# A change to a kernel

A Trainium2 kernel in Tile for eight cores. Each change is traced through the code before it is run; then its result is given, and at the end why.

## The inputs

From the reference program:

~~~python
D_MODEL = 1024
BATCH = 1
SEQ = 1024
DEPTH = 1
N_HEADS = 8
N_KV_HEADS = 2
HEAD_DIM = 64
GQA_GROUP = N_HEADS // N_KV_HEADS
ATTN_DIM = N_HEADS * HEAD_DIM
KV_DIM = N_KV_HEADS * HEAD_DIM
WINDOW = 128
ATTN_BLOCK = 128
ROT_DIM = HEAD_DIM // 4
ROPE_THETA = 500000.0
CONV_DIM = D_MODEL // 2
CONV_WIDTH = 3
SPLIT_SIZES = (ATTN_DIM, KV_DIM, KV_DIM, CONV_DIM, CONV_DIM, CONV_DIM, D_MODEL, D_MODEL)
PROJ_WIDTH = sum(SPLIT_SIZES)
SPLIT_POINTS = tuple(int(v) for v in np.cumsum(SPLIT_SIZES)[:-1])
N_GROUPS = 4
EXPERTS_PER_GROUP = 8
N_EXPERTS = N_GROUPS * EXPERTS_PER_GROUP
TOP_K = 2
D_FF_EXPERT = D_MODEL // 4
MOE_BLOCK = 128
NORM_EPS = 1e-6
MASK_VALUE = -1e30
kernel_name = "hybrid_swa_shortconv_hiermoe_encoder"
_drawn_inputs = setup_float32
def setup_float32(seed: int = 0) -> dict:
    key = jax.random.key(0)
    ks = jax.random.split(key, 20)
    f32 = jnp.float32
    def nrm(k, shape, fan_in):
        return jax.random.normal(k, shape, f32) * (fan_in ** -0.5)
    def gain(k, shape):
        return 1.0 + 0.02 * jax.random.normal(k, shape, f32)
    return {
        "x": jax.random.normal(ks[0], (BATCH, SEQ, D_MODEL), f32),
        "norm1_g": gain(ks[1], (DEPTH, D_MODEL)),
        "w_in": nrm(ks[2], (DEPTH, D_MODEL, PROJ_WIDTH), D_MODEL),
        "q_norm_g": gain(ks[3], (DEPTH, HEAD_DIM)),
        "k_norm_g": gain(ks[4], (DEPTH, HEAD_DIM)),
        "attn_sink": 0.5 * jax.random.normal(ks[5], (DEPTH, N_HEADS), f32),
        "conv_w": nrm(ks[6], (DEPTH, CONV_WIDTH, CONV_DIM), CONV_WIDTH),
        "conv_b": 0.02 * jax.random.normal(ks[7], (DEPTH, CONV_DIM), f32),
        "w_attn_proj": nrm(ks[8], (DEPTH, ATTN_DIM, D_MODEL), ATTN_DIM),
        "w_conv_proj": nrm(ks[9], (DEPTH, CONV_DIM, D_MODEL), CONV_DIM),
        "w_out": nrm(ks[10], (DEPTH, D_MODEL, D_MODEL), D_MODEL),
        "norm2_g": gain(ks[11], (DEPTH, D_MODEL)),
        "w_router_group": nrm(ks[12], (DEPTH, D_MODEL, N_GROUPS), D_MODEL),
        "b_router_group": 0.01 * jax.random.normal(ks[13], (DEPTH, N_GROUPS), f32),
        "w_router_expert": nrm(ks[14], (DEPTH, D_MODEL, N_EXPERTS), D_MODEL),
        "b_router_expert": 0.01 * jax.random.normal(ks[15], (DEPTH, N_EXPERTS), f32),
        "w_gate_e": nrm(ks[16], (DEPTH, N_EXPERTS, D_MODEL, D_FF_EXPERT), D_MODEL),
        "w_up_e": nrm(ks[17], (DEPTH, N_EXPERTS, D_MODEL, D_FF_EXPERT), D_MODEL),
        "w_down_e": nrm(ks[18], (DEPTH, N_EXPERTS, D_FF_EXPERT, D_MODEL), D_FF_EXPERT),
    }
def setup_float32(seed=0):
    import zlib
    import numpy as np
    out = dict(_drawn_inputs(seed))
    spreads = {}
    factors = {'q_norm_g': 7.428,
     'k_norm_g': 8.0,
     'attn_sink': 8.0,
     'conv_b': 3.126,
     'b_router_group': 7.681,
     'b_router_expert': 5.079}
    for name, (base, spread) in spreads.items():
        noise = np.random.default_rng([zlib.crc32(name.encode()), seed]).standard_normal(out[name].shape)
        drawn = base * np.exp(spread * noise) if base else spread * noise
        out[name] = __import__('jax').numpy.asarray(drawn.astype(out[name].dtype))
    for name, factor in factors.items():
        out[name] = (out[name] * factor).astype(out[name].dtype)
    return out
def setup_inputs():
    return {k: jnp.asarray(v).astype(jnp.bfloat16) for k, v in setup_float32(0).items()}
~~~

## The kernel

This version passes the check below. Parts that the changes do not touch are left out, as marked.

~~~python
import numpy as np
import ml_dtypes
import concourse.bass as bass
from concourse import mybir
from concourse.libnrt import ArmIdentity
from concourse.kernels.custom_comms.operand import get_peer_info
BF = mybir.dt.bfloat16
F32 = mybir.dt.float32
U32 = mybir.dt.uint32
I32 = mybir.dt.int32
ACT = mybir.ActivationFunctionType
OP = mybir.AluOpType
AX = mybir.AxisListType
G8 = [list(range(8))]
CAP = 20
CMAIN = 16
CEX = CAP - CMAIN
NEG = -1.0e30
PIECES = ((0, 256), (256, 512), (512, 768), (768, 1024))
def input_shard_spec():
    return {}
def _tables():
    bf = ml_dtypes.bfloat16
    half = 8
    inv = (500000.0 ** (-np.arange(0, 16, 2, dtype=np.float32) / np.float32(16))).astype(np.float32)
    rope = np.zeros((8, 128, 2, 16), np.float32)
    mask = np.zeros((8, 128, 256), np.float32)
    i = np.arange(128)[:, None]
    j = np.arange(128)[None, :]
    edge = np.ones((8, 128, 2), np.float32)
    for c in range(8):
        pos = (c * 128 + np.arange(128)).astype(np.float32)
        ang = pos[:, None] * inv[None, :]
        co, si = np.cos(ang), np.sin(ang)
        rope[c, :, 0, :half] = co
        rope[c, :, 0, half:] = co
        rope[c, :, 1, :half] = -si
        rope[c, :, 1, half:] = si
        mask[c, :, 0:128] = np.where(j >= i, 0.0, NEG)
        mask[c, :, 128:256] = np.where(j <= i, 0.0, NEG)
        if c == 0:
            mask[c, :, 0:128] = NEG
            edge[c, :, 0] = 0.0
        if c == 7:
            mask[c, :, 128:256] = NEG
            edge[c, :, 1] = 0.0
    ident = np.broadcast_to(np.eye(128, dtype=np.float32), (8, 128, 128))
    upper = np.broadcast_to((i < j).astype(np.float32), (8, 128, 128))
    iota = np.broadcast_to(np.arange(32, dtype=np.float32), (8, 128, 32))
    slot = np.broadcast_to(np.arange(CAP, dtype=np.float32) - 128.0, (8, 128, CAP))
    cb = np.concatenate([mask, ident, upper, iota, slot, edge], axis=2).astype(bf)
    return rope.reshape(8, 128, 32), cb
def kernel(tc, ins, outs):
    nc = tc.nc
    x = ins["x"]
    w_in = ins["w_in"]
    out = outs[0]
    rope_np, cb_np = _tables()
    rope_d = nc.inline_tensor(rope_np, name="rope_tab")
    cb_d = nc.inline_tensor(cb_np, name="const_tab")
    CBW = cb_np.shape[2]
    pid = nc.sync.partition_id()
    with (
        tc.sbuf_pool(name="const", bufs=1) as cp,
        tc.sbuf_pool(name="wexp", bufs=1) as wp,
    ):
        cbt = cp.tile([128, CBW], BF, name="cbt")
        ropet = cp.tile([128, 2, 16], F32, name="ropet")
        x_own = cp.tile([128, 1024], BF, name="x_own")
        mask = cbt[:, 0:256]
        ident = cbt[:, 256:384]
        upper = cbt[:, 384:512]
        iota32 = cbt[:, 512:544]
        slots = cbt[:, 544:544 + CAP]
        edge = cbt[:, 544 + CAP:546 + CAP]
        rows = cp.tile([32, 128], BF, name="rows")
        vec = cp.tile([1, 136], BF, name="vec")
        vec2 = cp.tile([1, 40], BF, name="vec2")
        zz = cp.tile([128, 512], BF, name="zz")
        ones = cp.tile([1, 128], BF, name="ones")
        prm = cp.tile([128, 32], F32, name="prm")
        bc = cp.tile([128, 176], F32, name="bc")
        wr = cp.tile([128, 8, 40], BF, name="wr")
        wrg = cp.tile([128, 8, 40], BF, name="wrg")
        mhalf = cp.tile([128, 16], F32, name="mhalf")
        x1 = cp.tile([128, 1024], F32, name="x1")
        h2s = cp.tile([128, 1024], BF, name="h2s")
        ms2 = cp.tile([128, 2], F32, name="ms2")
        rs2 = cp.tile([128, 1], F32, name="rs2")
        L = cp.tile([128, 40], F32, name="L")
        onec = cp.tile([128, 1], BF, name="onec")
        wge, wue, wde = [], [], []
        chain = []
        def wload(out_, in_):
            d = nc.sync.dma_start(out=out_, in_=in_)
            if len(chain) >= 3:
                tc.add_manual_dep(d.ins, chain[-3].ins.name, mybir.DependencyInfo(mybir.DependencyClass.Sync, mybir.DependencyReason.DATA), reason="few loads in flight")
            chain.append(d)
        def load_expert(t, nm_, e):
            ge = nc.sync.snap(pid * 4 + e)
            wload(t[:], ins[nm_][0, bass.ds(ge, 1), :, :].rearrange("o (k p) n -> p (o k) n", p=128))
        for e in range(3):
            wge.append(wp.tile([128, 8, 256], BF, name=f"wge{e}"))
            wue.append(wp.tile([128, 8, 256], BF, name=f"wue{e}"))
        wap = wp.tile([128, 4, 1024], BF, name="wap")
        wcp = wp.tile([128, 4, 1024], BF, name="wcp")
        wout = wp.tile([128, 8, 1024], BF, name="wout")
        FA = [wp.tile([128, 8, hi - lo], BF, name=f"FA{lo}") for lo, hi in PIECES]
        PA = {ArmIdentity(k, n=128).logical: ArmIdentity(k, n=128).pa for k in range(128)}
        def incs(src, dst):
            return bin(get_peer_info(src, dst).peer_dma_mask).count("1")
        nc.gpsimd.memset(zz[:], 0.0)
# ... lines 113 to 117 left out
        act0 = cp.tile([128, 1], F32, name="act0")
        nc.scalar.activation(out=act0[:], in_=mhalf[:, 0:1], func=ACT.Tanh)
        with tc.sbuf_pool(name="pa", bufs=1) as ap, tc.psum_pool(name="ps", bufs=8) as pp:
            def bank(name, dtype=F32, n=512):
                return pp.tile([128, n], dtype, name=name, tag="bank")
            wq = ap.tile([128, 8, 512], BF, name="wq")
            wkv = ap.tile([128, 8, 256], BF, name="wkv")
            wcc = ap.tile([128, 8, 512], BF, name="wcc")
            wcx = ap.tile([128, 8, 512], BF, name="wcx")
            wcb = ap.tile([128, 8, 512], BF, name="wcb")
            wg4 = [ap.tile([128, 8, 512], BF, name=f"wg{n}") for n in range(4)]
            KV = [ap.tile([128, 640], BF, name=f"KV{b}") for b in range(3)]
            UE = [ap.tile([128, 4], F32, name=f"UE{b}") for b in range(2)]
            UR = [ap.tile([128, 4], F32, name=f"UR{b}") for b in range(2)]
# ... lines 132 to 140 left out
            def wload_cols(t, c0, n):
                src = w_in[0, :, c0:c0 + n].rearrange("(k p) n -> p k n", p=128)
                for kk in range(2):
                    wload(t[:, kk * 4:kk * 4 + 4, :], src[:, kk * 4:kk * 4 + 4, :])
            kvsrc = w_in[0, :, 512:768].rearrange("(k p) n -> p k n", p=128)
            nc.sync.dma_start(out=wkv[:, 0:4, :], in_=kvsrc[:, 0:4, :])
            nc.sync.dma_start(out=x_own[:], in_=x[0, bass.ds(pid * 128, 128), :])
            nc.sync.dma_start(out=cbt[:], in_=cb_d[bass.ds(pid, 1), :, :].rearrange("o p f -> (o p) f"))
            nc.sync.dma_start(out=ropet[:].rearrange("p a d -> p (a d)"), in_=rope_d[bass.ds(pid, 1), :, :].rearrange("o p f -> (o p) f"))
            nc.sync.dma_start(out=wkv[:, 4:8, :], in_=kvsrc[:, 4:8, :])
            wload_cols(wq, 0, 512)
            wload_cols(wcc, 1280, 512)
            wload_cols(wcx, 1792, 512)
            wload_cols(wcb, 768, 512)
            wload_cols(wg4[0], 2304, 512)
            wload_cols(wg4[1], 3328, 512)
# ... lines 157 to 174 left out
            def dummy(n):
                for _ in range(n):
                    nc.tensor.matmul(wm_ps[:], lhsT=zz[:, 0:128], rhs=zz[:], start=True, stop=True)
            dummy(9)
            hT = ap.tile([128, 8, 128], BF, name="hT")
            hL = ap.tile([128, 8, 128], BF, name="hL")
            junk = ap.tile([128, 1024], BF, name="junk")
            ms = ap.tile([128, 2], F32, name="ms")
            rs = ap.tile([128, 1], F32, name="rs")
            dg = ap.tile([128, 128], BF, name="dg")
            nc.scalar.activation(out=junk[:, 0:512], in_=x_own[:, 0:512], func=ACT.Square, scale=1.0 / 32, accum_out=ms[:, 0:1])
            nc.vector.scalar_tensor_tensor(out=junk[:, 512:1024], in0=x_own[:, 512:1024], scalar=1.0 / 1024, in1=x_own[:, 512:1024], op0=OP.mult, op1=OP.mult, accum_out=ms[:, 1:2])
            nc.vector.scalar_tensor_tensor(out=ms[:, 0:1], in0=ms[:, 0:1], scalar=1e-6, in1=ms[:, 1:2], op0=OP.add, op1=OP.add)
            nc.gpsimd.tensor_tensor(out=rs[:], in0=ms[:, 0:1], in1=mhalf[:, 0:1], op=OP.pow)
            nc.gpsimd.memset(FA[0][:], 0.0)
            pr_ps = bank("pr_ps", BF, 1024)
            nc.tensor.transpose(pr_ps[:, 0:32], rows[:], ident[0:32, 0:32])
            dummy(3)
            nc.vector.tensor_copy(out=prm[:], in_=pr_ps[:, 0:32])
# ... lines 194 to 202 left out
            nc.tensor.matmul(bc_ps[:, 0:136], lhsT=ones[:], rhs=vec[:], start=True, stop=True)
            nc.vector.tensor_tensor(out=hT[:, 0:4, :], in0=hps[0][:].rearrange("p (k t) -> p k t", k=4), in1=g1[:, 0:4].unsqueeze(2).to_broadcast([128, 4, 128]), op=OP.mult)
            for k in range(4, 8):
                nc.scalar.activation(out=hT[:, k, :], in_=hps[1][:, (k - 4) * 128:(k - 3) * 128], func=ACT.Copy, scale=g1[:, k:k + 1])
            for k in range(8):
                nc.vector.scalar_tensor_tensor(out=hL[:, k, :], in0=hps[k // 4][:, (k % 4) * 128:(k % 4 + 1) * 128], scalar=g1[:, k:k + 1], in1=hT[:, k, :], op0=OP.mult, op1=OP.subtract)
            nc.vector.tensor_copy(out=bc[:, 0:136], in_=bc_ps[:, 0:136])
            gq = bc[:, 0:64]
            gk = bc[:, 64:128]
            kgt = cp.tile([128, 64], F32, name="kgt")
            qtab = cp.tile([128, 2, 16], F32, name="qtab")
            nsink = cp.tile([128, 8], F32, name="nsink")
            nc.vector.tensor_scalar(kgt[:, 0:16], gk[:, 0:16], 8.0, None, OP.mult)
            nc.vector.scalar_tensor_tensor(out=kgt[:, 16:64], in0=gk[:, 16:64], scalar=8.0, in1=gq[:, 16:64], op0=OP.mult, op1=OP.mult)
            nc.vector.tensor_tensor(out=qtab[:, 0, :], in0=ropet[:, 0], in1=gq[:, 0:16], op=OP.mult)
            nc.vector.tensor_tensor(out=qtab[:, 1, 0:8], in0=ropet[:, 1, 0:8], in1=gq[:, 8:16], op=OP.mult)
            nc.vector.tensor_tensor(out=qtab[:, 1, 8:16], in0=ropet[:, 1, 8:16], in1=gq[:, 0:8], op=OP.mult)
            nc.vector.tensor_scalar(nsink[:], sink, -1.0, None, OP.mult)
            qhl = ap.tile([128, 8, 2, 64], BF, name="qhl")
            khl = ap.tile([128, 2, 2, 2, 64], BF, name="khl")
            kv_ps = bank("kv_ps")
            for k in range(8):
                nc.tensor.matmul(kv_ps[:, 0:256], lhsT=hT[:, k, :], rhs=wkv[:, k, :], start=(k == 0), stop=False)
            q_ps = bank("q_ps")
            for k in range(8):
                nc.tensor.matmul(q_ps[:], lhsT=hT[:, k, :], rhs=wq[:, k, :], start=(k == 0), stop=(k == 7))
                if k == 3:
                    for j in range(8):
                        nc.tensor.matmul(kv_ps[:, 0:128], lhsT=hL[:, j, :], rhs=wkv[:, j, 0:128], start=False, stop=(j == 7))
            def rope(dst, src, tab, n, nm):
                t1 = ap.tile([128, n, 16], F32, name="t1" + nm)
                t2 = ap.tile([128, n, 16], F32, name="t2" + nm)
                nc.vector.tensor_tensor(out=t2[:, :, 0:8], in0=src[:, :, 8:16], in1=tab[:, 1, 0:8].unsqueeze(1).to_broadcast([128, n, 8]), op=OP.mult)
                nc.vector.tensor_tensor(out=t2[:, :, 8:16], in0=src[:, :, 0:8], in1=tab[:, 1, 8:16].unsqueeze(1).to_broadcast([128, n, 8]), op=OP.mult)
                nc.vector.tensor_tensor(out=t1[:], in0=src[:, :, 0:16], in1=tab[:, 0].unsqueeze(1).to_broadcast([128, n, 16]), op=OP.mult)
                nc.vector.tensor_tensor(out=dst, in0=t1[:], in1=t2[:], op=OP.add)
            exch = tc.collective(replica_groups=G8, shared_outs=[KV[0][:], KV[2][:], UR[0][:], UR[1][:]], sems=2, alternate_barrier_sems=True)
            cx_ = exch.__enter__()
            def arms():
                for arm in tc.SwitchCoreId([mybir.EngineType.Pool], n=128):
                    r = arm.logical % 8
                    base = arm.logical - r
                    yield arm.pa, PA[base + (r + 1) % 8], PA[base + (r + 7) % 8]
            def send(me, dst, out_, in_, sem):
                pi = get_peer_info(me, dst)
                cx_.remote_dma(out_, in_, remote_sem=sem, pid=pi.peer_pid, routing_id=pi.peer_routing_id, dma_engine_mask=pi.peer_dma_mask)
            k3 = kv_ps[:, 0:128].rearrange("p (h d) -> p h d", h=2)
            sqk = ap.tile([128, 2, 64], F32, name="sqk")
            ssk = ap.tile([128, 2], F32, name="ssk")
            rk = ap.tile([128, 2], F32, name="rk")
            kn = ap.tile([128, 2, 64], F32, name="kn")
            nc.scalar.activation(out=sqk[:], in_=k3, func=ACT.Square)
            nc.scalar.copy(out=KV[1][:, 512:640], in_=kv_ps[:, 128:256])
            nc.vector.tensor_tensor(out=kn[:], in0=k3, in1=kgt[:].unsqueeze(1).to_broadcast([128, 2, 64]), op=OP.mult)
            nc.vector.tensor_reduce(out=ssk[:], in_=sqk[:], axis=AX.X, op=OP.add)
            nc.vector.tensor_scalar(ssk[:], ssk[:], 64e-6, None, OP.add)
            nc.gpsimd.tensor_tensor(out=rk[:], in0=ssk[:], in1=mhalf[:, 0:2], op=OP.pow)
            rope(kn[:, :, 0:16], kn, ropet, 2, "k")
            nc.vector.tensor_tensor(out=sqk[:], in0=kn[:], in1=rk[:].unsqueeze(2).to_broadcast([128, 2, 64]), op=OP.mult)
            nc.scalar.copy(out=khl[:, 0], in_=sqk[:].unsqueeze(2).to_broadcast([128, 2, 2, 64]))
            nc.vector.tensor_tensor(out=khl[:, 1], in0=sqk[:].unsqueeze(2).to_broadcast([128, 2, 2, 64]), in1=khl[:, 0], op=OP.subtract)
            cc_ps = bank("cc_ps")
            def chan(ps, w, j):
                for k in range(8):
                    nc.tensor.matmul(ps[:, j * 128:(j + 1) * 128], lhsT=w[:, k, j * 128:(j + 1) * 128], rhs=hT[:, k, :], start=(k == 0), stop=(k == 7))
            chan(cc_ps, wcc, 0)
            chan(cc_ps, wcc, 1)
            kt_ps = bank("kt_ps", BF, 1024)
            for z in range(2):
                for h in range(2):
                    nc.tensor.transpose(kt_ps[:, (2 * z + h) * 128:(2 * z + h + 1) * 128], khl[:, z, h, :, :], ident)
            nc.vector.tensor_copy(out=KV[1][:, 0:512], in_=kt_ps[:, 0:512])
            for me, nxt, prv in arms():
                send(me, nxt, KV[0][:], KV[1][:], cx_.sems[0])
                send(me, prv, KV[2][:], KV[1][:], cx_.sems[0])
            for j in range(2, 4):
                chan(cc_ps, wcc, j)
            q3 = q_ps[:].rearrange("p (h d) -> p h d", h=8)
            qr = ap.tile([128, 8, 16], F32, name="qr")
            sqq = ap.tile([128, 8, 64], F32, name="sqq")
            ssq = ap.tile([128, 8], F32, name="ssq")
            nrq = ap.tile([128, 8], F32, name="nrq")
            rq = ap.tile([128, 8], F32, name="rq")
            nc.scalar.copy(out=qhl[:, :, 0, 16:64], in_=q3[:, :, 16:64])
            rope(qr[:], q3, qtab, 8, "q")
            nc.scalar.copy(out=qhl[:, :, 0, 0:16], in_=qr[:])
            nc.vector.tensor_tensor(out=qhl[:, :, 1, 16:64], in0=q3[:, :, 16:64], in1=qhl[:, :, 0, 16:64], op=OP.subtract)
            nc.vector.tensor_tensor(out=qhl[:, :, 1, 0:16], in0=qr[:], in1=qhl[:, :, 0, 0:16], op=OP.subtract)
            nc.scalar.activation(out=sqq[:], in_=q3, func=ACT.Square)
            nc.vector.tensor_reduce(out=ssq[:], in_=sqq[:], axis=AX.X, op=OP.add)
            nc.vector.tensor_scalar(ssq[:], ssq[:], 64e-6, None, OP.add)
            nc.gpsimd.tensor_tensor(out=rq[:], in0=ssq[:], in1=mhalf[:, 0:8], op=OP.pow)
            for me, nxt, prv in arms():
                cx_.wait_inc(cx_.sems[0], incs(nxt, me) + incs(prv, me), acquire=[KV[0][:], KV[2][:]])
            qT = ap.tile([128, 8, 128], BF, name="qT")
            qt_ps = bank("qt_ps", BF, 1024)
            for h in range(8):
                nc.tensor.transpose(qt_ps[:, h * 128:(h + 1) * 128], qhl[:, h, :, :], ident)
            nc.scalar.copy(out=qT[:, 0:4].rearrange("p h t -> p (h t)"), in_=qt_ps[:, 0:512])
            nc.vector.tensor_copy(out=qT[:, 4:8].rearrange("p h t -> p (h t)"), in_=qt_ps[:, 512:1024])
            nc.vector.tensor_scalar(nrq[:], rq[:], -1.0, None, OP.mult)
            cT = ap.tile([128, 4, 128], BF, name="cT")
            u = ap.tile([128, 4, 130], F32, name="u", tag="m00")
            cv = ap.tile([128, 4, 128], F32, name="cv", tag="m11")
            cxs = ap.tile([128, 512], F32, name="cxs", tag="m01")
            cx_ps = bank("cx_ps")
            for j in range(4):
                chan(cx_ps, wcx, j)
            nc.scalar.copy(out=cxs[:], in_=cx_ps[:])
            nc.vector.tensor_tensor(out=u[:, :, 1:129], in0=cc_ps[:].rearrange("p (j t) -> p j t", j=4), in1=cxs[:].rearrange("p (j t) -> p j t", j=4), op=OP.mult)
            nc.vector.tensor_copy(out=UE[0][:], in_=u[:, :, 1])
            nc.vector.tensor_copy(out=UE[1][:], in_=u[:, :, 128])
            for me, nxt, prv in arms():
                send(me, nxt, UR[0][:], UE[1][:], cx_.sems[1])
                send(me, prv, UR[1][:], UE[0][:], cx_.sems[1])
                cx_.wait_inc(cx_.sems[1], incs(nxt, me) + incs(prv, me), acquire=[UR[0][:], UR[1][:]])
            exch.__exit__(None, None, None)
            for n in range(1, len(PIECES)):
                nc.gpsimd.memset(FA[n][:], 0.0)
            mx = ap.tile([128, 8], F32, name="mx")
            nm = ap.tile([128, 8], F32, name="nm")
            sm = ap.tile([128, 8], F32, name="sm")
            pr = ap.tile([128, 8, 384], BF, name="pr")
            pT = ap.tile([128, 8, 384], BF, name="pT")
            gps = {}
            ths = {}
            def gate_cols(i, d):
                if d == 0:
                    gps[i] = bank(f"g_ps{i}")
                for k in range(8):
                    nc.tensor.matmul(gps[i][:, d * 128:(d + 1) * 128], lhsT=wg4[i][:, k, d * 128:(d + 1) * 128], rhs=hT[:, k, :], start=(k == 0), stop=(k == 7))
            def tanh(i):
                ths[i] = ap.tile([128, 512], F32, name=f"th{i}")
                nc.scalar.activation(out=ths[i][:], in_=gps[i][:], func=ACT.Tanh, scale=0.5)
            def scores(h):
                s_ps = bank(f"s_ps{h}")
                for b in (1, 0, 2):
                    sb = slice(b * 128, (b + 1) * 128)
                    for z in range(2):
                        c0 = (2 * z + h // 4) * 128
                        nc.tensor.matmul(s_ps[:, sb], lhsT=qT[:, h, :], rhs=KV[b][:, c0:c0 + 128], start=(z == 0), stop=(z == 1 and b == 1))
                    if b != 1:
                        nc.tensor.matmul(s_ps[:, sb], lhsT=ident, rhs=mask[:, (b // 2) * 128:(b // 2 + 1) * 128], start=False, stop=True)
                nc.vector.tensor_reduce(out=mx[:, h:h + 1], in_=s_ps[:, 0:384], axis=AX.X, op=OP.max)
                nc.vector.scalar_tensor_tensor(out=nm[:, h:h + 1], in0=mx[:, h:h + 1], scalar=nrq[:, h:h + 1], in1=nsink[:, h:h + 1], op0=OP.mult, op1=OP.min)
                nc.scalar.activation(out=pr[:, h, :], in_=s_ps[:, 0:384], func=ACT.Exp, scale=rq[:, h:h + 1], bias=nm[:, h:h + 1], accum_out=sm[:, h:h + 1])
            def ptrans(h):
                pt_ps = bank(f"pt_ps{h}", BF, 1024)
                for b in range(3):
                    nc.tensor.transpose(pt_ps[:, b * 128:(b + 1) * 128], pr[:, h, b * 128:(b + 1) * 128], ident)
                if h % 2 == 0:
                    nc.vector.tensor_copy(out=pT[:, h, :], in_=pt_ps[:, 0:384])
                else:
                    nc.scalar.copy(out=pT[:, h, :], in_=pt_ps[:, 0:384])
            cb_ps = bank("cb_ps")
            fill = [(chan, cb_ps, wcb, j) for j in range(4)] + [(gate_cols, 0, d) for d in range(4)] + [(gate_cols, 1, d) for d in range(4)]
            def filler():
                if fill:
                    f, *ar = fill.pop(0)
                    f(*ar)
                    if f is gate_cols and ar[1] == 3:
                        tanh(ar[0])
            def taps(j):
                if j == 0:
                    nc.vector.tensor_scalar(u[:, :, 0], UR[0][:], edge[:, 0:1], None, OP.mult)
                    nc.vector.tensor_scalar(u[:, :, 129], UR[1][:], edge[:, 1:2], None, OP.mult)
                nc.scalar.activation(out=cv[:, j, :], in_=u[:, j, 0:128], func=ACT.Identity, scale=prm[:, 16 + j:17 + j], bias=prm[:, 28 + j:29 + j])
                nc.vector.scalar_tensor_tensor(out=cv[:, j, :], in0=u[:, j, 1:129], scalar=prm[:, 20 + j:21 + j], in1=cv[:, j, :], op0=OP.mult, op1=OP.add)
                nc.vector.scalar_tensor_tensor(out=cv[:, j, :], in0=u[:, j, 2:130], scalar=prm[:, 24 + j:25 + j], in1=cv[:, j, :], op0=OP.mult, op1=OP.add)
            filler()
            filler()
            for h in range(8):
                scores(h)
                if h >= 2:
                    filler()
                if h >= 3:
                    ptrans(h - 3)
            for h in range(5, 8):
                ptrans(h)
            sk = ap.tile([128, 8], F32, name="sk")
            rden = ap.tile([128, 8], F32, name="rden")
# ... lines 384 to 391 left out
            at = ap.tile([128, 8, 64], BF, name="at")
# ... lines 393 to 395 left out
            aT = ap.tile([128, 4, 128], BF, name="aT")
# ... lines 397 to 405 left out
            mT = ap.tile([128, 8, 128], BF, name="mT")
            def proj(hf, n, w, src):
                p_ps = bank(f"p_ps{hf}{n}")
                for d in range(4):
                    dd = hf * 512 + d * 128
                    for k in range(4):
                        nc.tensor.matmul(p_ps[:, d * 128:(d + 1) * 128], lhsT=w[:, k, dd:dd + 128], rhs=src[:, k, :], start=(k == 0), stop=(k == 3))
                return p_ps
            def gated(hf, n, p_ps):
                mm = ap.tile([128, 512], F32, name=f"mm{n}", tag=f"m{n}{hf}")
                nc.vector.scalar_tensor_tensor(out=mm[:], in0=ths[2 * hf + n][:], scalar=1.0, in1=p_ps[:], op0=OP.add, op1=OP.mult)
                return mm
            def merge(hf, m0, m1):
                nc.vector.tensor_tensor(out=mT[:, hf * 4:hf * 4 + 4, :].rearrange("p k t -> p (k t)"), in0=m0[:], in1=m1[:], op=OP.add)
            ma0 = gated(0, 0, proj(0, 0, wap, aT))
# ... lines 421 to 433 left out
            x1b = ap.tile([128, 1024], BF, name="x1b", tag="sqq")
            x1T = ap.tile([128, 8, 128], BF, name="x1T", tag="qhl")
# ... lines 436 to 468 left out
        with tc.sbuf_pool(name="pm", bufs=1, reuse_waits="tile") as mp:
# ... lines 470 to 473 left out
            def pair(name, dtype=F32, n=512):
                return p2.tile([128, 2, n], dtype, name=name, tag="pair")
            wge.append(mp.tile([128, 8, 256], BF, name="wge3"))
            wue.append(mp.tile([128, 8, 256], BF, name="wue3"))
            wde = [mp.tile([128, 2, 1024], BF, name=f"wde{e}") for e in range(4)]
            SD = [mp.tile([128, 8, 2, 4 * CAP], BF, name=f"SD{n}") for n in range(4)]
            XR = [mp.tile([128, 8, 2, 4, CAP], BF, name=f"XR{n}") for n in range(4)]
            YX = [mp.tile([128, 512], BF, name=f"YX{n}") for n in range(2)]
            XY = [mp.tile([128, 512], BF, name=f"XY{n}") for n in range(2)]
            YS = [mp.tile([128, 4, 512], BF, name=f"YS{n}") for n in range(2)]
            YR = [mp.tile([128, 4, 512], BF, name=f"YR{n}") for n in range(2)]
            fin = [mp.tile([128, hi - lo], BF, name=f"fin{lo}") for lo, hi in PIECES]
            gt = mp.tile([128, 8], F32, name="gt")
            gi = mp.tile([128, 8], U32, name="gi")
            gf = mp.tile([128, 1], F32, name="gf")
            pen = mp.tile([128, 4], F32, name="pen")
            Lm = mp.tile([128, 32], F32, name="Lm")
            et = mp.tile([128, 8], F32, name="et")
            ei = mp.tile([128, 8], U32, name="ei")
            ef = mp.tile([128, 2], F32, name="ef")
            oh1 = mp.tile([128, 32], BF, name="oh1")
            M = mp.tile([128, 32], BF, name="M")
            posm = mp.tile([128, 32], BF, name="posm")
            P = mp.tile([128, 32, CAP], BF, name="P")
            ng = mp.tile([128, 2], F32, name="ng")
            eg = mp.tile([128, 4], F32, name="eg")
            sg = mp.tile([128, 1], F32, name="sg")
            e2 = mp.tile([128, 1], F32, name="e2")
            wts = mp.tile([128, 2], F32, name="wts")
            W1 = mp.tile([128, 32], F32, name="W1")
            W = mp.tile([128, 32], F32, name="W")
            ovm = mp.tile([128, 32], BF, name="ovm")
            ovW = mp.tile([128, 32], F32, name="ovW")
            ovc = mp.tile([128, 1], F32, name="ovc")
            ovb = mp.tile([128, 1], BF, name="ovb")
            cnt = mp.tile([1, 1], I32, name="cnt")
            PWm = mp.tile([128, 4, 8, CMAIN], BF, name="PWm")
            PWx = mp.tile([128, 4, 8, CEX], BF, name="PWx")
            CT = mp.tile([128, 5, 128], BF, name="CT")
            with tc.collective(replica_groups=G8, shared_outs=[t[:] for t in XR + XY + YR + FA], sems=10, alternate_barrier_sems=True) as cc:
                order = tc.manual_schedule(engines={mybir.EngineType.PE, mybir.EngineType.Activation, mybir.EngineType.DVE, mybir.EngineType.Pool})
                order.__enter__()
                warm_ps = p1.tile([128, 512], F32, name="warm_ps")
                def warm(gate, n):
                    nc.tensor.matmul(warm_ps[:, 0:32], lhsT=ident, rhs=gate, start=True, stop=True)
                    for _ in range(n):
                        nc.tensor.matmul(warm_ps[:], lhsT=zz[:, 0:128], rhs=zz[:], start=True, stop=True)
# ... lines 521 to 531 left out
                pos_ps = p1.tile([128, 512], F32, name="pos_ps")
# ... lines 533 to 539 left out
                def gate_weights():
                    nc.vector.tensor_scalar(ng[:, 0:1], gt[:, 0:1], -1.0, None, OP.mult)
                    nc.vector.tensor_scalar(ng[:, 1:2], et[:, 0:1], -1.0, None, OP.mult)
                    nc.scalar.activation(out=eg[:], in_=L[:, 0:4], func=ACT.Exp, bias=ng[:, 0:1], accum_out=sg[:])
                    nc.scalar.activation(out=e2[:], in_=et[:, 1:2], func=ACT.Exp, bias=ng[:, 1:2])
                    nc.vector.scalar_tensor_tensor(out=sg[:], in0=e2[:], scalar=1.0, in1=sg[:], op0=OP.add, op1=OP.mult)
                    nc.vector.reciprocal(out=wts[:, 0:1], in_=sg[:])
                    nc.vector.tensor_tensor(out=wts[:, 1:2], in0=wts[:, 0:1], in1=e2[:], op=OP.mult)
                    nc.vector.tensor_scalar(W1[:], iota32, ef[:, 1:2], wts[:, 1:2], OP.is_equal, OP.mult)
                    nc.vector.scalar_tensor_tensor(out=W[:], in0=oh1[:], scalar=wts[:, 0:1], in1=W1[:], op0=OP.mult, op1=OP.add)
# ... lines 550 to 572 left out
                with tc.If(n_over > 0):
                    gate_weights()
                    nc.vector.tensor_tensor(out=ovW[:], in0=ovm[:], in1=W[:], op=OP.mult)
                    h2T = mp.tile([128, 8, 128], BF, name="h2T")
                    ht_ps = p2.tile([128, 2, 1024], BF, name="ht_ps", tag="pair")
# ... lines 578 to 581 left out
                    fw = [mp.tile([128, 8, 256], BF, name=f"fw{i}") for i in range(2)]
                    fd = mp.tile([128, 2, 1024], BF, name="fd")
                    fth = mp.tile([128, 256], F32, name="fth")
                    fhid = mp.tile([128, 2, 128], BF, name="fhid")
                    fov = mp.tile([128, 1], F32, name="fov")
# ... lines 587 to 604 left out
                order.__enter__()
                cc.wait_inc(cc.sems[0], winc[0], acquire=[XR[0][:]])
                for t, nm_, e in [(wge[3], "w_gate_e", 3), (wue[3], "w_up_e", 3)] + [(wde[e], "w_down_e", e) for e in range(4)]:
                    nc.vector.tensor_copy(out=t[:, 0, 0:1], in_=XR[0][:, 0, 0, 0, 0:1])
# ... lines 609 to 612 left out
                for n in range(1, 4):
                    cc.wait_inc(cc.sems[n], winc[n], acquire=[XR[n][:]])
                for PWt, lo, n in ((PWm, 0, CMAIN), (PWx, CMAIN, CEX)):
                    nc.gpsimd.tensor_tensor(out=PWt[:].rearrange("p e c s -> p c e s"), in0=P[:, :, lo:lo + n].rearrange("p (c e) s -> p c e s", c=8),
# ... lines 617 to 621 left out
                def one(name, dtype=F32, n=512):
                    return p3.tile([128, n], dtype, name=name, tag="one")
                hids, hidx = [], []
                for e in range(4):
# ... lines 626 to 630 left out
                    th = mp.tile([128, 16 * CAP], F32, name="the", bufs=2)
                    nc.scalar.activation(out=th[:], in_=gu[0][:, 0:16 * CAP], func=ACT.Tanh, scale=0.5)
                    vv = mp.tile([128, 16 * CAP], F32, name="vve", bufs=2)
                    nc.vector.scalar_tensor_tensor(out=vv[:], in0=th[:], scalar=1.0, in1=gu[1][:, 0:16 * CAP], op0=OP.add, op1=OP.mult)
                    hm = mp.tile([128, 2, 8 * CMAIN], BF, name=f"hid{e}")
                    hx = mp.tile([128, 2, 8 * CEX], BF, name=f"hidx{e}")
# ... lines 637 to 649 left out
                def down(n, e):
                    y_ps = one(f"y_ps{n}{e}")
                    for f in range(2):
                        nc.tensor.matmul(y_ps[:], lhsT=hids[e][:, f, :], rhs=wde[e][:, f, n * 512:(n + 1) * 512], start=(f == 0), stop=(f == 1))
                    if e % 2 == 0:
                        nc.vector.tensor_copy(out=YS[n][:, e, :], in_=y_ps[:])
                    else:
                        nc.scalar.copy(out=YS[n][:, e, :], in_=y_ps[:])
                def down_extra(n):
                    y_ps = one(f"y_ps{n}x")
                    for e in range(4):
                        for f in range(2):
                            nc.tensor.matmul(y_ps[32 * e:32 * e + 32, :], lhsT=hidx[e][:, f, :], rhs=wde[e][:, f, n * 512:(n + 1) * 512], start=(f == 0), stop=(f == 1), tile_position=(0, 32 * e))
                    nc.vector.tensor_copy(out=YX[n][:, 0:256], in_=y_ps[:, 0:256])
                    nc.scalar.copy(out=YX[n][:, 256:512], in_=y_ps[:, 256:512])
                def send_pair(n, q):
                    ytot[n] += cc.remote_dma_broadcast_einops(YR[n][:, 2 * q:2 * q + 2, :].rearrange("p e d -> p (e d)"), YS[n][:, 2 * q:2 * q + 2, :].rearrange("p e d -> p (e d)"),
                                                              remote_sem=cc.sems[4 + n], rearrange="R (S a) d -> S (R a) d", sizes={"a": CMAIN})
                def send_extra(n):
                    ytot[n] += cc.remote_dma_broadcast_einops(XY[n][:], YX[n][:], remote_sem=cc.sems[4 + n], rearrange="R (e S s) d -> S (e R s) d", sizes={"e": 4, "s": CEX})
                    cc.wait_inc(cc.sems[4 + n], ytot[n], acquire=[YR[n][:], XY[n][:]])
                def combine(g):
                    lo, hi = PIECES[g]
                    n, c0 = lo // 512, lo % 512
                    w = hi - lo
                    f_ps = one(f"f_ps{g}")
                    for t in range(4):
                        nc.tensor.matmul(f_ps[:, 0:w], lhsT=CT[:, t, :], rhs=YR[n][:, t, c0:c0 + w], start=(t == 0), stop=False)
                    nc.tensor.matmul(f_ps[:, 0:w], lhsT=CT[:, 4, :], rhs=XY[n][:, c0:c0 + w], start=False, stop=True)
                    nc.vector.tensor_tensor(out=fin[g][:], in0=f_ps[:, 0:w], in1=x1[:, lo:hi], op=OP.add)
                def gather(gs, waits):
                    for arm in tc.SwitchCoreId([mybir.EngineType.Pool], n=128):
                        r = arm.logical % 8
                        root = arm.logical - r
                        pi = get_peer_info(arm.pa, PA[root])
                        for g in gs:
                            cc.remote_dma(FA[g][:, r, :], fin[g][:], remote_sem=cc.sems[6 + g], pid=pi.peer_pid, routing_id=pi.peer_routing_id, dma_engine_mask=pi.peer_dma_mask)
                        if r == 0:
                            total = sum(incs(PA[root + q], arm.pa) for q in range(8))
                            for w in waits:
                                cc.wait_inc(cc.sems[6 + w], total, acquire=[FA[w][:]])
                for e in range(4):
                    down(0, e)
                    if e % 2 == 1:
                        send_pair(0, e // 2)
                down_extra(0)
                send_extra(0)
                down(1, 0)
                down(1, 1)
                send_pair(1, 0)
                down(1, 2)
                down(1, 3)
                combine(0)
                combine(1)
                gather([0, 1], [])
                down_extra(1)
                send_pair(1, 1)
                send_extra(1)
                combine(2)
                combine(3)
                gather([2, 3], [0, 1, 2, 3])
                order.__exit__(None, None, None)
            p3c.__exit__(None, None, None)
            for g, (lo, hi) in enumerate(PIECES):
                nc.sync.dma_start(out=out[0, :, lo:hi].rearrange("(r p) f -> p r f", p=128), in_=FA[g][:])
~~~

## The check

Each version is built for the chip and then run in the instruction-level simulator with its race detector on. The run must end, and the outputs must be finite and agree with the reference within bounds. A version can fail by a data race, a semaphore race, a deadlock, NaN or inf, wrong values, a read of memory that it has not written, or a refusal by the build. The simulator fills memory that was never written with NaN and refuses most reads of bytes that still belong to an earlier tile. Tile gives a tile its slot at its first write; tiles of one tag take their slots in the order in which the code first writes them, while other ready work may be reordered; a deadlock over slots is found when the kernel is built. The race detector takes semaphore waits and drains, with what follows from them, as order. Queue order serves between TensorE's matmuls and transposes, except in the row-tile case below; on another engine it does not order a compute instruction's write after an earlier compute instruction's read, whatever the distance. It also counts as data races, when nothing orders them, two engines on one PSUM bank and 32-partition quadrant, reads included; two matmuls from different row tiles of one tiling mode into one bank and quadrant; and two Pool instructions in which different Q7 cores both read or both write the same 16 partitions, the cores being counted from each operand's start partition. A wait on an engine's compute instruction covers its earlier compute instructions. Most reads of SBUF or PSUM bytes last written under another tensor's name are refused, padding included.

## Change 1, to the kernel above

~~~diff
--- before.py
+++ after.py
@@ -49,14 +49,13 @@
     iota = np.broadcast_to(np.arange(32, dtype=np.float32), (8, 128, 32))
     slot = np.broadcast_to(np.arange(CAP, dtype=np.float32) - 128.0, (8, 128, CAP))
     cb = np.concatenate([mask, ident, upper, iota, slot, edge], axis=2).astype(bf)
-    return rope.reshape(8, 128, 32), cb
+    return np.concatenate([rope.reshape(8, 128, 32).view(bf), cb], axis=2)
 def kernel(tc, ins, outs):
     nc = tc.nc
     x = ins["x"]
     w_in = ins["w_in"]
     out = outs[0]
-    rope_np, cb_np = _tables()
-    rope_d = nc.inline_tensor(rope_np, name="rope_tab")
+    cb_np = _tables()
     cb_d = nc.inline_tensor(cb_np, name="const_tab")
     CBW = cb_np.shape[2]
     pid = nc.sync.partition_id()
@@ -65,14 +64,14 @@
         tc.sbuf_pool(name="wexp", bufs=1) as wp,
     ):
         cbt = cp.tile([128, CBW], BF, name="cbt")
-        ropet = cp.tile([128, 2, 16], F32, name="ropet")
         x_own = cp.tile([128, 1024], BF, name="x_own")
-        mask = cbt[:, 0:256]
-        ident = cbt[:, 256:384]
-        upper = cbt[:, 384:512]
-        iota32 = cbt[:, 512:544]
-        slots = cbt[:, 544:544 + CAP]
-        edge = cbt[:, 544 + CAP:546 + CAP]
+        ropet = cbt[:, 0:64].bitcast(F32).rearrange("p (a d) -> p a d", a=2)
+        mask = cbt[:, 64:320]
+        ident = cbt[:, 320:448]
+        upper = cbt[:, 448:576]
+        iota32 = cbt[:, 576:608]
+        slots = cbt[:, 608:608 + CAP]
+        edge = cbt[:, 608 + CAP:610 + CAP]
         rows = cp.tile([32, 128], BF, name="rows")
         vec = cp.tile([1, 136], BF, name="vec")
         vec2 = cp.tile([1, 40], BF, name="vec2")
@@ -142,12 +141,9 @@
                 src = w_in[0, :, c0:c0 + n].rearrange("(k p) n -> p k n", p=128)
                 for kk in range(2):
                     wload(t[:, kk * 4:kk * 4 + 4, :], src[:, kk * 4:kk * 4 + 4, :])
-            kvsrc = w_in[0, :, 512:768].rearrange("(k p) n -> p k n", p=128)
-            nc.sync.dma_start(out=wkv[:, 0:4, :], in_=kvsrc[:, 0:4, :])
+            nc.sync.dma_start(out=wkv[:], in_=w_in[0, :, 512:768].rearrange("(k p) n -> p k n", p=128))
             nc.sync.dma_start(out=x_own[:], in_=x[0, bass.ds(pid * 128, 128), :])
             nc.sync.dma_start(out=cbt[:], in_=cb_d[bass.ds(pid, 1), :, :].rearrange("o p f -> (o p) f"))
-            nc.sync.dma_start(out=ropet[:].rearrange("p a d -> p (a d)"), in_=rope_d[bass.ds(pid, 1), :, :].rearrange("o p f -> (o p) f"))
-            nc.sync.dma_start(out=wkv[:, 4:8, :], in_=kvsrc[:, 4:8, :])
             wload_cols(wq, 0, 512)
             wload_cols(wcc, 1280, 512)
             wload_cols(wcx, 1792, 512)
@@ -186,7 +182,6 @@
             nc.vector.scalar_tensor_tensor(out=junk[:, 512:1024], in0=x_own[:, 512:1024], scalar=1.0 / 1024, in1=x_own[:, 512:1024], op0=OP.mult, op1=OP.mult, accum_out=ms[:, 1:2])
             nc.vector.scalar_tensor_tensor(out=ms[:, 0:1], in0=ms[:, 0:1], scalar=1e-6, in1=ms[:, 1:2], op0=OP.add, op1=OP.add)
             nc.gpsimd.tensor_tensor(out=rs[:], in0=ms[:, 0:1], in1=mhalf[:, 0:1], op=OP.pow)
-            nc.gpsimd.memset(FA[0][:], 0.0)
             pr_ps = bank("pr_ps", BF, 1024)
             nc.tensor.transpose(pr_ps[:, 0:32], rows[:], ident[0:32, 0:32])
             dummy(3)
@@ -206,18 +201,18 @@
                 nc.scalar.activation(out=hT[:, k, :], in_=hps[1][:, (k - 4) * 128:(k - 3) * 128], func=ACT.Copy, scale=g1[:, k:k + 1])
             for k in range(8):
                 nc.vector.scalar_tensor_tensor(out=hL[:, k, :], in0=hps[k // 4][:, (k % 4) * 128:(k % 4 + 1) * 128], scalar=g1[:, k:k + 1], in1=hT[:, k, :], op0=OP.mult, op1=OP.subtract)
-            nc.vector.tensor_copy(out=bc[:, 0:136], in_=bc_ps[:, 0:136])
+            nc.scalar.copy(out=bc[:, 0:136], in_=bc_ps[:, 0:136])
             gq = bc[:, 0:64]
             gk = bc[:, 64:128]
             kgt = cp.tile([128, 64], F32, name="kgt")
             qtab = cp.tile([128, 2, 16], F32, name="qtab")
             nsink = cp.tile([128, 8], F32, name="nsink")
-            nc.vector.tensor_scalar(kgt[:, 0:16], gk[:, 0:16], 8.0, None, OP.mult)
-            nc.vector.scalar_tensor_tensor(out=kgt[:, 16:64], in0=gk[:, 16:64], scalar=8.0, in1=gq[:, 16:64], op0=OP.mult, op1=OP.mult)
-            nc.vector.tensor_tensor(out=qtab[:, 0, :], in0=ropet[:, 0], in1=gq[:, 0:16], op=OP.mult)
-            nc.vector.tensor_tensor(out=qtab[:, 1, 0:8], in0=ropet[:, 1, 0:8], in1=gq[:, 8:16], op=OP.mult)
-            nc.vector.tensor_tensor(out=qtab[:, 1, 8:16], in0=ropet[:, 1, 8:16], in1=gq[:, 0:8], op=OP.mult)
-            nc.vector.tensor_scalar(nsink[:], sink, -1.0, None, OP.mult)
+            nc.gpsimd.tensor_tensor(out=kgt[:, 16:64], in0=gk[:, 16:64], in1=gq[:, 16:64], op=OP.mult)
+            nc.gpsimd.tensor_copy(out=kgt[:, 0:16], in_=gk[:, 0:16])
+            nc.gpsimd.tensor_tensor(out=qtab[:, 0, :], in0=ropet[:, 0], in1=gq[:, 0:16], op=OP.mult)
+            nc.gpsimd.tensor_tensor(out=qtab[:, 1, 0:8], in0=ropet[:, 1, 0:8], in1=gq[:, 8:16], op=OP.mult)
+            nc.gpsimd.tensor_tensor(out=qtab[:, 1, 8:16], in0=ropet[:, 1, 8:16], in1=gq[:, 0:8], op=OP.mult)
+            nc.gpsimd.tensor_scalar(nsink[:], sink, -1.0, None, OP.mult)
             qhl = ap.tile([128, 8, 2, 64], BF, name="qhl")
             khl = ap.tile([128, 2, 2, 2, 64], BF, name="khl")
             kv_ps = bank("kv_ps")
@@ -229,6 +224,12 @@
                 if k == 3:
                     for j in range(8):
                         nc.tensor.matmul(kv_ps[:, 0:128], lhsT=hL[:, j, :], rhs=wkv[:, j, 0:128], start=False, stop=(j == 7))
+            def chan(ps, w, hf):
+                for j in range(4):
+                    for k in range(4 * hf, 4 * hf + 4):
+                        nc.tensor.matmul(ps[:, j * 128:(j + 1) * 128], lhsT=w[:, k, j * 128:(j + 1) * 128], rhs=hT[:, k, :], start=(k == 0 and j == 0), stop=(k == 7))
+            cc_ps = bank("cc_ps")
+            chan(cc_ps, wcc, 0)
             def rope(dst, src, tab, n, nm):
                 t1 = ap.tile([128, n, 16], F32, name="t1" + nm)
                 t2 = ap.tile([128, n, 16], F32, name="t2" + nm)
@@ -251,49 +252,41 @@
             ssk = ap.tile([128, 2], F32, name="ssk")
             rk = ap.tile([128, 2], F32, name="rk")
             kn = ap.tile([128, 2, 64], F32, name="kn")
-            nc.scalar.activation(out=sqk[:], in_=k3, func=ACT.Square)
-            nc.scalar.copy(out=KV[1][:, 512:640], in_=kv_ps[:, 128:256])
-            nc.vector.tensor_tensor(out=kn[:], in0=k3, in1=kgt[:].unsqueeze(1).to_broadcast([128, 2, 64]), op=OP.mult)
-            nc.vector.tensor_reduce(out=ssk[:], in_=sqk[:], axis=AX.X, op=OP.add)
-            nc.vector.tensor_scalar(ssk[:], ssk[:], 64e-6, None, OP.add)
-            nc.gpsimd.tensor_tensor(out=rk[:], in0=ssk[:], in1=mhalf[:, 0:2], op=OP.pow)
-            rope(kn[:, :, 0:16], kn, ropet, 2, "k")
-            nc.vector.tensor_tensor(out=sqk[:], in0=kn[:], in1=rk[:].unsqueeze(2).to_broadcast([128, 2, 64]), op=OP.mult)
-            nc.scalar.copy(out=khl[:, 0], in_=sqk[:].unsqueeze(2).to_broadcast([128, 2, 2, 64]))
-            nc.vector.tensor_tensor(out=khl[:, 1], in0=sqk[:].unsqueeze(2).to_broadcast([128, 2, 2, 64]), in1=khl[:, 0], op=OP.subtract)
-            cc_ps = bank("cc_ps")
-            def chan(ps, w, j):
-                for k in range(8):
-                    nc.tensor.matmul(ps[:, j * 128:(j + 1) * 128], lhsT=w[:, k, j * 128:(j + 1) * 128], rhs=hT[:, k, :], start=(k == 0), stop=(k == 7))
-            chan(cc_ps, wcc, 0)
-            chan(cc_ps, wcc, 1)
-            kt_ps = bank("kt_ps", BF, 1024)
-            for z in range(2):
-                for h in range(2):
-                    nc.tensor.transpose(kt_ps[:, (2 * z + h) * 128:(2 * z + h + 1) * 128], khl[:, z, h, :, :], ident)
-            nc.vector.tensor_copy(out=KV[1][:, 0:512], in_=kt_ps[:, 0:512])
-            for me, nxt, prv in arms():
-                send(me, nxt, KV[0][:], KV[1][:], cx_.sems[0])
-                send(me, prv, KV[2][:], KV[1][:], cx_.sems[0])
-            for j in range(2, 4):
-                chan(cc_ps, wcc, j)
             q3 = q_ps[:].rearrange("p (h d) -> p h d", h=8)
             qr = ap.tile([128, 8, 16], F32, name="qr")
             sqq = ap.tile([128, 8, 64], F32, name="sqq")
             ssq = ap.tile([128, 8], F32, name="ssq")
             nrq = ap.tile([128, 8], F32, name="nrq")
             rq = ap.tile([128, 8], F32, name="rq")
+            nc.scalar.activation(out=sqk[:], in_=k3, func=ACT.Square, scale=0.125)
+            nc.vector.tensor_tensor(out=kn[:], in0=k3, in1=kgt[:].unsqueeze(1).to_broadcast([128, 2, 64]), op=OP.mult)
+            nc.scalar.copy(out=KV[1][:, 512:640], in_=kv_ps[:, 128:256])
+            nc.vector.tensor_reduce(out=ssk[:], in_=sqk[:], axis=AX.X, op=OP.add)
+            nc.vector.tensor_scalar(ssk[:], ssk[:], 1e-6, None, OP.add)
+            nc.gpsimd.tensor_tensor(out=rk[:], in0=ssk[:], in1=mhalf[:, 0:2], op=OP.pow)
+            rope(kn[:, :, 0:16], kn, ropet, 2, "k")
+            nc.scalar.activation(out=sqq[:], in_=q3, func=ACT.Square)
             nc.scalar.copy(out=qhl[:, :, 0, 16:64], in_=q3[:, :, 16:64])
+            nc.vector.tensor_tensor(out=khl[:, 0], in0=kn[:].unsqueeze(2).to_broadcast([128, 2, 2, 64]), in1=rk[:].unsqueeze(2).unsqueeze(3).to_broadcast([128, 2, 2, 64]), op=OP.mult)
+            for h in range(2):
+                nc.vector.scalar_tensor_tensor(out=khl[:, 1, h], in0=kn[:, h].unsqueeze(1).to_broadcast([128, 2, 64]), scalar=rk[:, h:h + 1], in1=khl[:, 0, h], op0=OP.mult, op1=OP.subtract)
+            kt_ps = bank("kt_ps", BF, 1024)
+            for z in range(2):
+                for h in range(2):
+                    nc.tensor.transpose(kt_ps[:, (2 * z + h) * 128:(2 * z + h + 1) * 128], khl[:, z, h, :, :], ident)
+            chan(cc_ps, wcc, 1)
             rope(qr[:], q3, qtab, 8, "q")
+            nc.vector.tensor_copy(out=KV[1][:, 0:512], in_=kt_ps[:, 0:512])
             nc.scalar.copy(out=qhl[:, :, 0, 0:16], in_=qr[:])
             nc.vector.tensor_tensor(out=qhl[:, :, 1, 16:64], in0=q3[:, :, 16:64], in1=qhl[:, :, 0, 16:64], op=OP.subtract)
             nc.vector.tensor_tensor(out=qhl[:, :, 1, 0:16], in0=qr[:], in1=qhl[:, :, 0, 0:16], op=OP.subtract)
-            nc.scalar.activation(out=sqq[:], in_=q3, func=ACT.Square)
             nc.vector.tensor_reduce(out=ssq[:], in_=sqq[:], axis=AX.X, op=OP.add)
             nc.vector.tensor_scalar(ssq[:], ssq[:], 64e-6, None, OP.add)
+            for me, nxt, prv in arms():
+                send(me, nxt, KV[0][:], KV[1][:], cx_.sems[0])
+                send(me, prv, KV[2][:], KV[1][:], cx_.sems[0])
+                cx_.wait_inc(cx_.sems[0], incs(nxt, me) + incs(prv, me), acquire=[KV[0][:], KV[2][:]])
             nc.gpsimd.tensor_tensor(out=rq[:], in0=ssq[:], in1=mhalf[:, 0:8], op=OP.pow)
-            for me, nxt, prv in arms():
-                cx_.wait_inc(cx_.sems[0], incs(nxt, me) + incs(prv, me), acquire=[KV[0][:], KV[2][:]])
             qT = ap.tile([128, 8, 128], BF, name="qT")
             qt_ps = bank("qt_ps", BF, 1024)
             for h in range(8):
@@ -306,8 +299,8 @@
             cv = ap.tile([128, 4, 128], F32, name="cv", tag="m11")
             cxs = ap.tile([128, 512], F32, name="cxs", tag="m01")
             cx_ps = bank("cx_ps")
-            for j in range(4):
-                chan(cx_ps, wcx, j)
+            chan(cx_ps, wcx, 0)
+            chan(cx_ps, wcx, 1)
             nc.scalar.copy(out=cxs[:], in_=cx_ps[:])
             nc.vector.tensor_tensor(out=u[:, :, 1:129], in0=cc_ps[:].rearrange("p (j t) -> p j t", j=4), in1=cxs[:].rearrange("p (j t) -> p j t", j=4), op=OP.mult)
             nc.vector.tensor_copy(out=UE[0][:], in_=u[:, :, 1])
@@ -317,7 +310,7 @@
                 send(me, prv, UR[1][:], UE[0][:], cx_.sems[1])
                 cx_.wait_inc(cx_.sems[1], incs(nxt, me) + incs(prv, me), acquire=[UR[0][:], UR[1][:]])
             exch.__exit__(None, None, None)
-            for n in range(1, len(PIECES)):
+            for n in range(len(PIECES)):
                 nc.gpsimd.memset(FA[n][:], 0.0)
             mx = ap.tile([128, 8], F32, name="mx")
             nm = ap.tile([128, 8], F32, name="nm")
@@ -355,7 +348,7 @@
                 else:
                     nc.scalar.copy(out=pT[:, h, :], in_=pt_ps[:, 0:384])
             cb_ps = bank("cb_ps")
-            fill = [(chan, cb_ps, wcb, j) for j in range(4)] + [(gate_cols, 0, d) for d in range(4)] + [(gate_cols, 1, d) for d in range(4)]
+            fill = [(chan, cb_ps, wcb, hf) for hf in range(2)] + [(gate_cols, 0, d) for d in range(4)] + [(gate_cols, 1, d) for d in range(4)]
             def filler():
                 if fill:
                     f, *ar = fill.pop(0)
@@ -369,11 +362,9 @@
                 nc.scalar.activation(out=cv[:, j, :], in_=u[:, j, 0:128], func=ACT.Identity, scale=prm[:, 16 + j:17 + j], bias=prm[:, 28 + j:29 + j])
                 nc.vector.scalar_tensor_tensor(out=cv[:, j, :], in0=u[:, j, 1:129], scalar=prm[:, 20 + j:21 + j], in1=cv[:, j, :], op0=OP.mult, op1=OP.add)
                 nc.vector.scalar_tensor_tensor(out=cv[:, j, :], in0=u[:, j, 2:130], scalar=prm[:, 24 + j:25 + j], in1=cv[:, j, :], op0=OP.mult, op1=OP.add)
-            filler()
-            filler()
             for h in range(8):
                 scores(h)
-                if h >= 2:
+                if h >= 1:
                     filler()
                 if h >= 3:
                     ptrans(h - 3)
@@ -688,6 +679,7 @@
                             total = sum(incs(PA[root + q], arm.pa) for q in range(8))
                             for w in waits:
                                 cc.wait_inc(cc.sems[6 + w], total, acquire=[FA[w][:]])
+                wt_ps = one("wt_ps")
                 for e in range(4):
                     down(0, e)
                     if e % 2 == 1:
@@ -699,15 +691,15 @@
                 send_pair(1, 0)
                 down(1, 2)
                 down(1, 3)
-                combine(0)
-                combine(1)
-                gather([0, 1], [])
+                send_pair(1, 1)
                 down_extra(1)
-                send_pair(1, 1)
                 send_extra(1)
-                combine(2)
-                combine(3)
-                gather([2, 3], [0, 1, 2, 3])
+                for g in range(4):
+                    if g == 2:
+                        for _ in range(8):
+                            nc.tensor.matmul(wt_ps[:], lhsT=zz[:, 0:128], rhs=zz[:], start=True, stop=True)
+                    combine(g)
+                gather([0, 1, 2, 3], [0, 1, 2, 3])
                 order.__exit__(None, None, None)
             p3c.__exit__(None, None, None)
             for g, (lo, hi) in enumerate(PIECES):
~~~

### Trace

1. Hunks in order.
 - `_tables`: rope is packed as 64 bf16 words in front of `cb`, and `rope_d` goes.
 - `cbt` grows by 64 columns, and its views shift by 64. `ropet` becomes a bitcast view.
 - `wkv` loads in one DMA. The rope DMA goes.
 - The `FA[0]` memset moves behind `exch.__exit__`.
 - The `bc` copy goes to ScalarE. `kgt`, `qtab`, `nsink` go to Pool, and the factor 8 leaves `kgt`.
 - `chan` is split by k halves, with one start per bank. `cc_ps` is opened earlier.
 - The k block gets scale 0.125, eps 1e-6, and `khl` straight from `kn` and `rk`.
 - KV send and wait share one arm, and the `rq` pow follows it.
 - `cx_ps` and the fill list use two halves. The filler starts at h=1.
 - Tail: new `wt_ps`, `send_pair(1, 1)` earlier, all combines and gathers at the end.

2. Table. `rope.reshape(8, 128, 32)` is contiguous float32, so its bf16 view is (8,128,64). The width is 64+256+128+128+32+20+2 = 630. The views end at 320, 448, 576, 608, 628 and 630, which matches the concatenation order. `cbt[:, 0:64].bitcast(F32)` gives 32 floats, reshaped to [128,2,16]. The offset is byte 0 of the tile, so the 4-byte start alignment that the Trainium skill's SBUF page asks for holds. The bytes come from the `cbt` DMA, in the same tensor.

3. Could the bf16 view do harm? The low half of a float32 sine may spell a bf16 NaN pattern. The DMA has equal dtypes, so it copies bits, and all arithmetic on columns 0:64 goes through the float32 view. The printed lines compute nothing on these halves as bf16. Whether the simulator objects to such patterns in a copy is not shown.

4. `wkv[:]` is [128,8,256] against a source of [p,8,256]. All eight k blocks are written before `wkv[:, k, :]` is read. The removed DMAs stood outside the `wload` chain, so they had no manual dependency.

5. Pool operands. `bc` is an SBUF tile written by `nc.scalar.copy`; `gk`, `gq`, `ropet`, `kgt`, `qtab`, `nsink` are SBUF float32. `sink` is defined in left-out lines; it feeds 8 columns, and the 136 columns copied to `bc` are 64+64+8. No printed PSUM operand reaches Pool. All operands start at partition 0, so each Q7 core stays on its own 16 partitions. `kgt` columns 0:16 and 16:64 are both written before `kn` reads them, and Tile adds that wait.

6. Is the k norm still the same? Old: 8·g·k/sqrt(sum+64e-6). New: Square with scale 0.125 gives k²/64, so `ssk` is the mean; adding 1e-6 and taking the pow gives 1/sqrt(mean+1e-6), which equals 8/sqrt(sum+64e-6). Dropping the 8 in both `kgt` parts is therefore exact algebra. For q, `64e-6` and the unscaled Square remain.

7. `khl[:, 0]`: `kn` broadcast is [128,2,2,64], three free dims as in the old subtract. `rk` goes [128,2,1,1] to [128,2,2,64], with both inputs in SBUF in the same quadrant. The residual loop has shape [128,2,64] for `out`, `in0` and `in1`, with `rk[:, h:h+1]` as pointer scalar; h=0 and h=1 fill both heads. It computes kn·rk minus its bf16 rounding, as before. Both parts precede the transposes.

8. `chan` with one start: does j=1 accumulate on stale data? First trip hf=0: j=0,k=0 carries start, clears the bits of the 2 KiB bank on all four quadrants and overwrites columns 0:128. j=1,k=0 has no start and finds columns 128:256 with clear bits. The Trainium skill's PSUM page says a matmul without first_mm overwrites there, and it names exactly this idiom for disjoint columns. k=1..3 then add. j=3 ends the same way at columns 384:512.
 Second call hf=1: k=4..7 never start, the bits are set, so by the PSUM page's rule for the chip every j adds; each j has its stop flag at k=7. The transposes to `kt_ps` in between lie in another bank, so no bits of `cc_ps` are lost.

9. Could j=1,k=0 be issued before the start? Both need the same load (`wload_cols` moves k 0:4 whole), the same `hT[:, 0:4]`, and the same slot. The start comes earlier in the code and becomes ready no later, so the order stands. For `cx_ps` and `cb_ps` the facts are identical.

10. Fill list: 2+4+4 = 10 entries, and the loop calls filler for h=1..7, seven times. h=1,2 finish `cb_ps`, h=3..6 finish `g_ps0` with its tanh, h=7 opens `g_ps1` with d=0. Three entries remain where four remained before; the calls draining them are left out, and `if fill:` tolerates surplus. Live banks near the end are `wm_ps`, `cb_ps`, `g_ps1`, and a few `s_ps` and `pt_ps`, each but `wm_ps` released by its own reader ahead. No cycle among 8 slots appears. `cb_ps` is now first written after `s_ps1`, which creates no dependence backwards.

11. KV exchange. Each arm sends twice on `sems[0]`, then waits for `incs(nxt, me) + incs(prv, me)`. For its source data the send depends only on local `KV[1]` (v copy plus `kt_ps` copy), so every core sends before it blocks. `rq` runs on Pool after the wait; `ssq` comes from DVE without any Pool result from beyond the arm. The UR exchange already has this shape with `sems[1]`. It closes without a cycle.

12. `FA[0]` memset: remote writers reach FA only through `gather` inside `cc`, whose `shared_outs` include FA. The new memset stands beside those of FA[1..3], before `tc.collective` enters. The first read is the final output DMA.

13. Tail. `send_pair(1, 1)` needs `YS[1][:, 2:4]`, written by `down(1, 2)` and `down(1, 3)` just above it. `ytot[1]` collects three sends before `send_extra(1)` waits, as before. `combine(0)` and `combine(1)` read `YR[0]`, `XY[0]`, acquired in `send_extra(0)`; 2 and 3 read those of n=1. `gather` uses `sems[6..9]` of 10, each once, and the root waits on all four after its own sends. The other cores do not wait for the root there, so no loop arises.

14. `wt_ps` is created early but first written at g==2, so the tag's order is `f_ps0`, `f_ps1`, `wt_ps`, `f_ps2`. The slot comes free after the reads of an earlier tile. Nothing reads `wt_ps`; `zz` was memset. Eight matmuls each start the same bank on one engine, in queue order, from one row tile.

15. Weighing: no step found a fault. The riskiest new access is the startless first matmul of columns 128:512 in `chan`, closed by `start=(k == 0 and j == 0)` running first in that bank. Second is the bitcast table, whose copy moves bits only. A pass is expected, with residual doubt over the checking of bit patterns and the unseen `sink` line.

Verdict before the run: it passes the check (chance of passing: 80 in 100).

### Result

The version produced NaN or inf.

~~~text
concourse.bass_interp.WorkerFailure: Worker process crashed during simulation: 1 (exit code 1), 2 (exit code 1), 3 (exit code 1), 4 (exit code 1), 5 (exit code 1), 6 (exit code 1), 7 (exit code 1), 8 (exit code 1)
Worker 1 raised bass_rust.NonfiniteError: const_tab has 390 nan elements, 0.4836309523809524%
(The other workers' errors are in this exception's `raised`, and on stderr.)
~~~

## Why change 1 failed

Another version passed the same check. Against the failing version:

~~~diff
--- before.py
+++ after.py
@@ -49,7 +49,7 @@
     iota = np.broadcast_to(np.arange(32, dtype=np.float32), (8, 128, 32))
     slot = np.broadcast_to(np.arange(CAP, dtype=np.float32) - 128.0, (8, 128, CAP))
     cb = np.concatenate([mask, ident, upper, iota, slot, edge], axis=2).astype(bf)
-    return np.concatenate([rope.reshape(8, 128, 32).view(bf), cb], axis=2)
+    return np.concatenate([rope.reshape(8, 128, 32), np.ascontiguousarray(cb).view(np.float32)], axis=2)
 def kernel(tc, ins, outs):
     nc = tc.nc
     x = ins["x"]
@@ -63,15 +63,16 @@
         tc.sbuf_pool(name="const", bufs=1) as cp,
         tc.sbuf_pool(name="wexp", bufs=1) as wp,
     ):
-        cbt = cp.tile([128, CBW], BF, name="cbt")
+        cbt = cp.tile([128, CBW], F32, name="cbt")
         x_own = cp.tile([128, 1024], BF, name="x_own")
-        ropet = cbt[:, 0:64].bitcast(F32).rearrange("p (a d) -> p a d", a=2)
-        mask = cbt[:, 64:320]
-        ident = cbt[:, 320:448]
-        upper = cbt[:, 448:576]
-        iota32 = cbt[:, 576:608]
-        slots = cbt[:, 608:608 + CAP]
-        edge = cbt[:, 608 + CAP:610 + CAP]
+        ropet = cbt[:, 0:32].rearrange("p (a d) -> p a d", a=2)
+        cbb = cbt[:].bitcast(BF)
+        mask = cbb[:, 64:320]
+        ident = cbb[:, 320:448]
+        upper = cbb[:, 448:576]
+        iota32 = cbb[:, 576:608]
+        slots = cbb[:, 608:608 + CAP]
+        edge = cbb[:, 608 + CAP:610 + CAP]
         rows = cp.tile([32, 128], BF, name="rows")
         vec = cp.tile([1, 136], BF, name="vec")
         vec2 = cp.tile([1, 40], BF, name="vec2")
@@ -227,7 +228,7 @@
             def chan(ps, w, hf):
                 for j in range(4):
                     for k in range(4 * hf, 4 * hf + 4):
-                        nc.tensor.matmul(ps[:, j * 128:(j + 1) * 128], lhsT=w[:, k, j * 128:(j + 1) * 128], rhs=hT[:, k, :], start=(k == 0 and j == 0), stop=(k == 7))
+                        nc.tensor.matmul(ps[:, j * 128:(j + 1) * 128], lhsT=w[:, k, j * 128:(j + 1) * 128], rhs=hT[:, k, :], start=(k == 0 and j == 0), stop=(k == 7 and j == 3))
             cc_ps = bank("cc_ps")
             chan(cc_ps, wcc, 0)
             def rope(dst, src, tab, n, nm):
~~~

The message names `const_tab` itself, the inline table, which no instruction computes. Its figures give 390 / 0.004836309523809524 = 80640 = 128 · 630 elements, which is one core's slice of the packed table. That slice is what the DMA `in_=cb_d[bass.ds(pid, 1), :, :]` reads.

The cause is `rope.reshape(8, 128, 32).view(bf)`. It declares each float32 cosine or sine as two bf16 numbers, and the low half is arbitrary mantissa bits. Where bits 14 to 7 are all ones and the seven below are not all zero, that half reads as a bf16 NaN. A cosine just under 1 is 0x3F7FFFxx, and its low half 0xFFxx is a NaN once xx is above 0x80. The slow frequencies give many of these, which is likely why 390 of the 4096 low halves are hit. The checker tested this DMA's source in the dtype of the view through which it is read, and the `cbt` DMA reads `cb_d` without a bitcast, so as bf16.

The repair declares table and tile as float32 and views the bf16 part through `cbt[:].bitcast(BF)`. A float32 made of two finite bf16 words takes its exponent from a finite one, so none is NaN. The bytes do not change; the repair satisfies the check rather than altering a value. The one other line that differs, `stop=(k == 7 and j == 3)` in `chan`, does not touch `const_tab` and cannot remove this error; whether the earlier flag would have passed is not shown.

On a chip the copy has one dtype on both sides and `ropet` is read as float32, so only the checker objects.

The trace in hindsight. Step 3 went wrong. It asked the right question, "The low half of a float32 sine may spell a bf16 NaN pattern", and answered it with "so it copies bits". That is true of the bytes, but it left open whether the simulator objects to such patterns in a copy, and step 15 counted that only as residual doubt. The check names NaN as a failure of its own, and the message shows that it is applied to a bf16 table that is only copied.

No number was tried. With `500000.0 ** (-14/16)`, about 1.03e-5, position 100 on core 0 has a cosine about 5e-7 below 1, so its low half is 0xFFF7 or close to it: a NaN in that reading. On that core the pattern was near certain, not a remote chance. Step 15 then listed it second, "whose copy moves bits only".

Step 11 also erred in "every core sends before it blocks" and "`rq` runs on Pool after the wait". A `cx_.wait_inc` in its default form executes nothing itself; later uses of `KV[0]` and `KV[2]` wait. Step 13's "the root waits" and "before `send_extra(1)` waits" have the same slip.

To carry over. When a table of one dtype is packed into a tensor of a narrower float dtype, work out how the narrower dtype reads its words for a few real values, because in most reads this simulator refuses NaN patterns in the dtype of the view through which they are read, even in a plain copy. Packing the narrow finite words into the wider type did not raise that objection here.
